# A change to a kernel

A Trainium2 kernel in raw Bass. Each change is traced through the code before it is run; then its result is given, and at the end why.

## The inputs

From the reference program:

~~~python
D_MODEL = 1024
BATCH = 1
SEQ = 256
DEPTH = 2
MEM_LEN = 256
XA_HEADS = 4
XA_HEAD_DIM = D_MODEL // XA_HEADS
D_FF = 256 * ((8 * D_MODEL // 3 + 255) // 256)
BRANCH_W = D_MODEL // 2
S5_GROUP = 16
S5_GROUPS = BRANCH_W // S5_GROUP
S5_STATE = 64
LRU_HEADS = 8
LRU_HEAD_DIM = BRANCH_W // LRU_HEADS
LRU_CONV = 4
LRU_C = 8.0
RW_HEAD_DIM = 64
RW_HEADS = BRANCH_W // RW_HEAD_DIM
RW_DECAY_RANK = 64
RW_A_RANK = 64
RW_GATE_RANK = 128
RW_COLS = 3 * BRANCH_W + RW_DECAY_RANK + RW_A_RANK + RW_GATE_RANK
N_BRANCH = 3
IN_COLS = BRANCH_W + 2 * BRANCH_W + RW_COLS + N_BRANCH * D_MODEL
IN_SPLITS = [BRANCH_W, 2 * BRANCH_W, 3 * BRANCH_W, 3 * BRANCH_W + RW_COLS]
RW_SPLITS = [BRANCH_W, 2 * BRANCH_W, 3 * BRANCH_W, 3 * BRANCH_W + RW_DECAY_RANK,
             3 * BRANCH_W + RW_DECAY_RANK + RW_A_RANK]
ALPHA = (2 * DEPTH) ** 0.25
BETA = (8 * DEPTH) ** -0.25
LN_EPS = 1e-5
RW_GN_EPS = 64e-5
kernel_name = "hybrid_s5_rglru_rwkv7_deepnorm_trunk"
~~~

The reference program's inputs, by name, type and shape:

~~~text
x: float32 [1, 256, 1024]
mem: float32 [1, 256, 1024]
ffn1_wg: float32 [2, 1024, 2816]
ffn1_wu: float32 [2, 1024, 2816]
ffn1_wd: float32 [2, 2816, 1024]
ln1_g: float32 [2, 1024]
ln1_b: float32 [2, 1024]
w_in: float32 [2, 1024, 6400]
s5_lam_re: float32 [2, 32, 64]
s5_lam_im: float32 [2, 32, 64]
s5_log_dt: float32 [2, 32]
s5_b_re: float32 [2, 32, 64, 16]
s5_b_im: float32 [2, 32, 64, 16]
s5_c_re: float32 [2, 32, 16, 64]
s5_c_im: float32 [2, 32, 16, 64]
s5_d: float32 [2, 512]
s5_glu_w1: float32 [2, 512, 1024]
s5_glu_w2: float32 [2, 512, 1024]
lru_conv_w: float32 [2, 4, 512]
lru_conv_b: float32 [2, 512]
lru_wa: float32 [2, 8, 64, 64]
lru_ba: float32 [2, 512]
lru_wx: float32 [2, 8, 64, 64]
lru_bx: float32 [2, 512]
lru_lambda: float32 [2, 512]
lru_w_out: float32 [2, 512, 1024]
rw_mu: float32 [2, 1792]
rw_w0: float32 [2, 512]
rw_w_up: float32 [2, 64, 512]
rw_a0: float32 [2, 512]
rw_a_up: float32 [2, 64, 512]
rw_g_up: float32 [2, 128, 512]
rw_k_k: float32 [2, 512]
rw_k_a: float32 [2, 512]
rw_r_k: float32 [2, 8, 64]
rw_ln_g: float32 [2, 512]
rw_ln_b: float32 [2, 512]
rw_w_out: float32 [2, 512, 1024]
mix_w_out: float32 [2, 1024, 1024]
ln2_g: float32 [2, 1024]
ln2_b: float32 [2, 1024]
xa_wq: float32 [2, 1024, 1024]
xa_wkv: float32 [2, 1024, 2048]
xa_wo: float32 [2, 1024, 1024]
ln3_g: float32 [2, 1024]
ln3_b: float32 [2, 1024]
ffn2_wg: float32 [2, 1024, 2816]
ffn2_wu: float32 [2, 1024, 2816]
ffn2_wd: float32 [2, 2816, 1024]
ln4_g: float32 [2, 1024]
ln4_b: float32 [2, 1024]
~~~

## The kernel

This version passes the check below. Parts that the changes do not touch are left out, as marked.

~~~python
from contextlib import ExitStack
import concourse.bass as bass
import numpy as np
from concourse import mybir
ALU = mybir.AluOpType
ACT = mybir.ActivationFunctionType
AX = mybir.AxisListType
F32 = mybir.dt.float32
F32R = mybir.dt.float32r
P = 128
D = 1024
T = 256
# ... lines 13 to 19 left out
NT = T // P
# ... lines 21 to 51 left out
    at, where = start, {}
# ... lines 53 to 107 left out
PIECES = [(kind, j, m) for kind, j in PLAN if kind not in NOT_WEIGHTS for m in range(2)]
# ... lines 109 to 120 left out
ROTA_AT = {x: n for n, x in enumerate(ROTA)}
ZORD = [x[1] for x in PLAN if x[0] == "z"]
def trunk(nc, io, consts, out):
    with ExitStack() as ctx:
# ... lines 125 to 135 left out
        def sem(name, n=None):
            s = nc.alloc_semaphore(name)
            per_layer[s.name] = n
            return s
        def at(s, n):
            return s, layer[0] * per_layer[s.name] + n
# ... lines 142 to 144 left out
        xtok_t, _ = sb("x_tok", NT * D)
# ... lines 146 to 173 left out
        HALF_PI, TINY, GNE, NEG_HALF, LNE, ONE, ZERO = (ccol(k) for k in range(7))
# ... lines 175 to 178 left out
        xtok = view(xtok_t, 0, NT, D)
# ... lines 180 to 199 left out
        vm = view(reg_r, 6144, 2, D)
# ... lines 201 to 207 left out
        memtok = view(reg_z, LX_AT, 2, D)
# ... lines 209 to 232 left out
        lnbc = view(work, 0, 2, D)
# ... lines 234 to 247 left out
        mtmp = view(reg_a, 4096, NW, T)
        col = {}
        used = [0]
        def small_cols(name, n):
# ... lines 252 to 260 stand in the diff
        ang, rnd, phi, s1, c1, aab = (small_cols(n, NS) for n in ("ang", "rnd", "phi", "s1", "c1", "aab"))
        nre, nim, fr, fi, t1, t2 = (small_cols(n, NS) for n in ("nre", "nim", "fr", "fi", "t1", "t2"))
        lbr, rho2, fr1, fi1 = (small_cols(n, NS) for n in ("lbr", "rho2", "fr1", "fi1"))
        dt_raw = small_cols("dt_raw", 2)
        u_, w_, w2_, pl = (small_cols(n, NW) for n in ("u", "w", "w2", "pl"))
        sp8, sp8n, omka, alam = (small_cols(n, NW) for n in ("sp8", "sp8n", "omka", "alam"))
        pC = small_cols("pC", NQ).rearrange("p (t c) -> p t c", t=NW)
        kkn = small_cols("kkn", 2 * NT * NW)
        nmax, rsum, rinv = (small_cols(n, 2 * XH) for n in ("nmax", "rsum", "rinv"))
        assert used[0] <= 512
        banks = [ctx.enter_context(nc.psum_tensor(f"bank{b}", [P, 512], F32)) for b in range(4)]
        upper = ctx.enter_context(nc.psum_tensor("banks4to7", [P, 2048], F32))
        banks += [upper[:, 512 * b:512 * b + 512] for b in range(4)]
# ... lines 274 to 279 left out
        def rota(kind, j, b=0):
# ... lines 281 to 292 left out
        s_piece = sem("piece_multiplied", len(PIECES))
# ... lines 294 to 310 left out
        s_h = sem("hidden_done", NF)
        s_lny = sem("ln_residual_read", 8)
        s_lnv = sem("ln_variance", 8)
        s_lnr = sem("ln_rstd", 8)
        s_lnb = sem("ln_bias", 4)
# ... lines 316 to 323 stand in the diff
        s_xg = sem("x_tok_gain_applied", 14)
        s_xgd = sem("x_tok_scaled_by_dve", 2)
        s_p1 = sem("prep_dve", 4)
        s_p2 = sem("prep_act", 6)
        s_p3 = sem("prep_pool", 6)
# ... lines 329 to 392 left out
        s_mean = sem("rwkv_mean", 1)
        s_yc = sem("rwkv_centred", 1)
        s_ysq = sem("rwkv_centred_squared", 1)
        s_var = sem("rwkv_variance", 1)
        s_gnr = sem("rwkv_std", 1)
        s_yrw = sem("rwkv_gated", 1)
# ... lines 399 to 405 stand in the diff
        s_kv = sem("memory_kv_evac", 8)
        s_memT = sem("memory_turned", 4)
        s_memTe = sem("memory_turned_evac", 4)
        s_q = sem("q_evac", 4)
        s_sc = sem("scores", 4)
# ... lines 411 to 457 left out
        def source(l, kind, j, m):
            def rows(w, k0, nk, c0, n):
                part = w[l, bass.ds(k0 * P, nk * P), bass.ds(c0, n)]
# ... lines 461 to 464 left out
            if kind in ("d0", "d1", "mix", "wo"):
                w = {"d0": "ffn1_wd", "d1": "ffn2_wd", "mix": "mix_w_out", "wo": "xa_wo"}[kind]
                return rows(io[w], j * 2 + m, 1, 0, D)
            if kind == "v":
                return rows(io["xa_wkv"], ND // 2 * m, ND // 2, D + 256 * j, 256)
            w, c0 = {"g0": ("ffn1_wg", 0), "u0": ("ffn1_wu", 0), "g1": ("ffn2_wg", 0), "u1": ("ffn2_wu", 0),
                     "z": ("w_in", 0), "gate": ("w_in", GATE0), "k": ("xa_wkv", 0),
                     "q": ("xa_wq", 0)}[kind]
            return rows(io[w], 0, ND, j * 256 + (c0 + P * m), P)
        def slot(ring, i, nk, cols):
            return ring[:, i * PIECE:i * PIECE + nk * cols].rearrange("p (k n) -> p k n", k=nk)
        def number(kind, j, m, l=None):
# ... lines 477 to 483 left out
        def hi_flat(f):
            return ring_hi[:, (f % SPLIT) * PIECE:(f % SPLIT + 1) * PIECE]
        def split_index(kind, j, m=1, ahead=0, l=None, further=True):
            i = min(SPLIT_AT[number(kind, j, m, l)] + ahead, len(SPLITS) - 1)
# ... lines 488 to 493 stand in the diff
            eng.wait_ge(*at(s_piece, INDEX[(kind, j, 1)] + 1))
        class Steps:
            def __init__(self, eng, chain):
                self.eng, self.chain, self.n = eng, chain, {}
            def mark(self, ins, s):
                ins.then_inc(s, 1)
                self.n[s.name] = self.n.get(s.name, 0) + 1
                return self.n[s.name]
            def then(self, ins, s=None):
                s = s or self.chain
                self.eng.wait_ge(s, self.mark(ins, s))
        block = ctx.enter_context(nc.Block())
        @block.sync
        def _(sp):
            sp.dma_start(cst[:, 0:P], consts[:, 0:P]).then_inc(s_pre, 16)
            for t in range(NT):
                sp.dma_start(xtok[:, t, :], io["x"][0, t * P:(t + 1) * P, :]).then_inc(s_prex[t], 16)
            def parameters(l):
# ... lines 512 to 516 left out
                for name, (r0, n) in PCOL_A.items():
                    if name == "log_dt":
                        a = io["s5_log_dt"][l].rearrange("(s g) -> s g", g=2)
                        out.append((dt_raw[r0:r0 + n, :], a, s_par))
                        continue
# ... lines 522 to 524 left out
                    elif name == "conv_w":
# ... lines 526 to 533 left out
                for par in range(2):
                    for g, name in enumerate(("lru_wa", "lru_wx")):
                        out.append((view(wgate, 512 * g, NW, P)[C * par:C * par + C, :, C * par:C * par + C],
                                    io[name][l].rearrange("(t h) i j -> h i t j", h=2)[par], s_raw))
                for g, name in enumerate(("s5_b_re", "s5_b_im")):
# ... lines 539 to 541 left out
                for g, name in enumerate(("s5_c_re", "s5_c_im")):
# ... lines 543 to 547 left out
            def piece(l, n):
                kind, j, m = PIECES[n]
                n += l * len(PIECES)
                if n >= RAW:
                    sp.wait_ge(s_piece, n - RAW + 1)
                src, nk, cols = source(l, kind, j, m)
                sp.dma_start(slot(raw, n % RAW, nk, cols), src).then_inc(s_w[n % RAW], 16)
            for l in range(L):
                params = parameters(l)
                if l == 0:
# ... lines 558 to 562 left out
                    for n in range(RAW, len(PIECES)):
                        piece(0, n)
                        for dst, src, s in params[:13 if n < RAW + 2 else 4]:
                            sp.dma_start(dst, src).then_inc(s, 16)
                        del params[:13 if n < RAW + 2 else 4]
                else:
                    for n in range(len(PIECES)):
                        piece(l, n)
                        for dst, src, s in params[4 * n:4 * n + 4]:
                            sp.dma_start(dst, src).then_inc(s, 16)
            for t in range(NT):
                sp.wait_ge(s_last[t], 1)
                sp.dma_start(out[0, t * P:(t + 1) * P, :], xtok[:, t, :]).then_inc(s_out, 16)
            sp.wait_ge(s_out, 16 * NT)
        @block.tensor
        def _(pe):
            mm = nc.tensor.matmul
            def claim(kind, j, b=0):
# ... lines 581 to 583 left out
                elif layer[0]:
# ... lines 585 to 593 left out
            def mm3(o, a, b, first, last, **kw):
                mm(o, a[0], b[0], start=first, stop=False, **kw)
                mm(o, a[0], b[1], start=False, stop=False, **kw)
                return mm(o, a[1], b[0], start=False, stop=last, **kw)
            def half_chunk(kind, j, m, src, ready=None):
                if kind in PLAIN:
# ... lines 600 to 602 left out
                    for c in range(2):
                        for k in range(NW):
                            last = mm(o[:, c * T:(c + 1) * T], w[:, k, c * P:(c + 1) * P], src[:, k, :],
                                      start=(k == 0), stop=(k == NW - 1))
                elif kind in WIDE:
# ... lines 608 to 611 left out
                    for k in range(ND):
                        mm(both, hi[:, k, :], xT_both[:, :, k, :], start=(k == 0), stop=(k == ND - 1), skip_group_check=True)
                    lo = take(kind, j, m)[1]
                    for k in range(ND):
                        last = mm(o[:, 0:T], lo[:, k, :], src[0][:, k, :], start=False, stop=(k == ND - 1),
                                  skip_group_check=True)
                else:
# ... lines 619 to 622 left out
                    for i, k in enumerate(range(ND) if kind == "k" else (4, 5, 0, 1, 6, 7, 2, 3)):
                        if ready is not None and i % 2 == 0:
                            ready(k // 2)
                        last = mm3(o[:, m * T:(m + 1) * T], [x[:, k, :] for x in w], [x[:, k, :] for x in src],
                                   i == 0, i == ND - 1)
                last.then_inc(s_piece, 1)
            def first_chunk(kind, j, n):
                order, wide = (4, 5, 6, 7, 0, 1, 2, 3), kind in WIDE
                ws, os = [], []
                for m in range(2):
# ... lines 633 to 635 left out
                    ws.append(take(kind, j, m))
                    for i, k in enumerate(order):
                        if m == 0 and i % 2 == 0:
                            if n is None:
                                pe.wait_ge(s_preA if k < 4 else s_preD, k // 2 % 2 + 1)
                            elif k < 4:
# ... lines 642 to 644 left out
                        for w in ws[m]:
                            mm(os[m][0], w[:, k, :], xT[0][:, k, :], start=((wide or m == 0) and i == 0 and w is ws[m][0]),
                               stop=(wide and i == ND - 1 and w is ws[m][1]), skip_group_check=True)
                for m in range(2):
                    for i, k in enumerate(order):
                        if m == 0 and i % 2 == 0:
                            if n is None:
                                pe.wait_ge(s_preX, i // 2 + 1)
                            elif k < 4:
# ... lines 654 to 656 left out
                        last = mm(os[m][1], ws[m][0][:, k, :], xT[1][:, k, :], start=False,
                                  stop=(i == ND - 1), skip_group_check=True)
                    last.then_inc(s_piece, 1)
            def by_channel(kind, j, src, ready=None):
                half_chunk(kind, j, 0, src, ready)
                half_chunk(kind, j, 1, src)
            def token_piece(kind, j, m, src, first):
                w = take(kind, j, m)
                for t in range(NT):
                    for h in range(2):
                        last = mm3(banks[4 + 2 * t + h][:, :], [x[:, held(kind, j) + m, t * P:(t + 1) * P] for x in src],
                                   [x[:, 0, 512 * h:512 * (h + 1)] for x in w], first and m == 0, False)
                last.then_inc(s_piece, 1)
            def by_token(kind, j, src, first, last_chunk):
                if last_chunk:
                    return token_last(kind, j, src)
                for m in range(2):
# ... lines 674 to 688 stand in the diff
                        if kind == "g0" and j == 0 and layer[0] == 0:
                            first_chunk(kind, j, None)
                            pe.wait_ge(s_cst, 16)
                        elif kind[0] == "g" and j == 0:
                            first_chunk(kind, j, 2 if i else -1)
                        else:
                            by_channel(kind, j, xT)
                    elif kind == "cT":
                        turn_bc("cT", (0, 1))
                    elif kind == "rowsT":
# ... lines 699 to 704 left out
                    else:
                        if j == 0 and (i or layer[0]):
                            pe.wait_ge(*at(s_lny, 3 * NT * i))
                        pe.wait_ge(*at(s_hl, i * (NF // 2) + j + 1))
                        by_token(kind, j, hT, j == 0, j == NF // 2 - 1)
            def ln_turn(n, between=None):
                def turn(t, d):
# ... lines 712 to 727 stand in the diff
                for b in bs:
                    o, src = claim(kind, 0, b), (c_bd if kind == "cT" else b_bd)[b]
                    pe.wait_ge(*at(s_p3, b + 1 + (2 if kind == "bT" else 0)))
                    for t in range(NW):
                        last = nc.tensor.transpose(o[:, t * P:(t + 1) * P], src[:, t, :], ident)
                    last.then_inc(s_bcT, 1)
            def s5_k0():
                o = claim("k0", 0)
                for t in range(NW):
                    for i in range(2):
                        for q in range(4):
                            c = slice(32 * q, 32 * q + 32)
                            last = mm(o[c, 32 * t:32 * t + 32], b_bd[i][:, t, c], view(cT, 512 * i, NW, P)[:, t, c],
                                      start=(t == 0 and i == 0), stop=(i == 1), skip_group_check=True)
                last.then_inc(s_k0, 1)
            pe.wait_ge(s_pre, 16)
            for t in range(NT):
                pe.wait_ge(s_prex[t], 16)
                for b in (2, 3, 0, 1):
                    for d in (2 * b, 2 * b + 1):
                        last = nc.tensor.transpose(banks[4 + b][:, (d % 2) * T + t * P:(d % 2) * T + (t + 1) * P],
                                                   xtok[:, t, d * P:(d + 1) * P], ident)
# ... lines 750 to 753 left out
            for l in range(L):
# ... lines 755 to 764 left out
                def s5_in(t):
                    if t == 0:
                        pe.wait_ge(*at(s_z, 2))
                        pe.wait_ge(*at(s_bce, 6))
                        pe.wait_ge(*at(s_lny, 2))
                    else:
                        pe.wait_ge(*at(s_fwd, 2 * t))
                    for i in range(2):
                        for j, w in enumerate((bT1, bT)):
# ... lines 774 to 779 left out
                def s5_out(t):
# ... lines 781 to 785 left out
                    def term(j, at_k, n, w, c, i, stop=False):
                        for q in range(4):
                            r = slice(32 * q, 32 * q + 32)
                            last = mm(o[r, j, at_k:at_k + n], w[:, t, r], s5n[t % 2][q % 2][:, c, q // 2, i, 0:n],
                                      start=False, stop=stop, skip_group_check=True)
                        return last
                    for q in range(4):
                        r = slice(32 * q, 32 * q + 32)
                        mm(o[r, 0, :], k0T[r, t, :], zu2[r, t, :, 0], start=True, stop=False, skip_group_check=True)
# ... lines 795 to 806 left out
                for step in (("in", 1), None, ("out", 0), ("in", 2), None, ("out", 1), ("in", 3), None, ("out", 2), None):
# ... lines 808 to 810 left out
                    if step is None:
                        continue
# ... lines 813 to 960 left out
                for i in range(5):
# ... lines 962 to 970 left out
                    kind, j, src = fill[i]
# ... lines 972 to 990 left out
                for c in range(NC):
# ... lines 992 to 1024 left out
                    for h in range(8):
# ... lines 1026 to 1029 left out
                        last = mm(o, SV[:, c, h, :], G[:, 2 * q + par, C:P], start=(t == 0), stop=(c == 0),
                                  skip_group_check=True)
                    if c >= 1:
                        for h in range(8):
                            t, par = h // 2, h % 2
                            r = slice(C * par, C * par + C)
                            last = mm(banks[5 - par][r, 256 + t * C:256 + (t + 1) * C], S0[c % 2][r, t, :],
                                      AR[r, t, c, 1, :], start=False, stop=True, skip_group_check=True)
# ... lines 1038 to 1049 left out
                last.then_inc(s_mean, 1)
                def memory_values(j):
                    o = claim("v", j)
                    for m in range(2):
                        w = take("v", j, m)
                        for t in range(2):
                            for k in range(ND // 2):
                                last = mm3(o[:, t * 256:(t + 1) * 256],
                                           [x[:, ND // 2 * m + k, t * P:(t + 1) * P] for x in memT],
                                           [x[:, k, :] for x in w], m == 0 and t == 0 and k == 0,
                                           m == 1 and k == ND // 2 - 1, skip_group_check=True)
                        last.then_inc(s_piece, 1)
# ... lines 1062 to 1136 left out
        def _(act):
            st = Steps(act, c_act)
            def f(o, i, func, **kw):
                return nc.scalar.activation(o, i, func, **kw)
            hi_at = [0]
            def hi_to(kind, j, m=1, ahead=0, l=None, further=True):
                while hi_at[0] <= split_index(kind, j, m, ahead, l, further):
                    i = hi_at[0]
                    if i >= SPLIT:
                        act.wait_ge(s_piece, SPLITS[i - SPLIT] + 1)
# ... lines 1147 to 1149 left out
            def normalise(n, t):
                if t == 1:
                    act.wait_ge(*at(s_lnc, n + 1))
                    act.wait_ge(*at(s_lnr, NT * n + 2))
                    x = xtok[:, 1, 0:512]
# ... lines 1155 to 1161 stand in the diff
                        ins = f(o[:, d, :], bank(4 + b, 2, T)[:, d % 2, :], ACT.Identity, scale=pc(f"ln{n}_g", d),
                                bias=pc(f"ln{n}_b", d))
                    return ins
                for b in range(2):
                    act.wait_ge(*at(s_lnT, 5 * n + 4 + b))
# ... lines 1167 to 1173 left out
            def hidden_hi(i, j):
                hi_to(f"u{i}", j, 1, ahead=2)
                act.wait_ge(*at(s_h, i * (NF // 2) + j + 1))
                if j >= HELD:
                    done_chunk(act, f"d{i}", j - HELD)
                at_j = held("d", j)
                st.mark(f(hT[0][:, at_j:at_j + 2, :].rearrange("p a t -> p (a t)"), htmp[j % 2], ACT.Copy), s_hh)
            def rotation(q, *piece):
                act.wait_ge(*at(s_rot, 4 * q + 1))
                sl = slice(8 * q, 8 * q + 8)
                st.mark(f(sinT[:, sl, :], rot[0], ACT.Sin, scale=float(np.pi)), s_rots)
                hi_to(*piece)
                act.wait_ge(*at(s_rot, 4 * q + 2))
                st.mark(f(cosT[:, sl, :], rot[1], ACT.Sin, scale=-float(np.pi), bias=HALF_PI), s_rots)
# ... lines 1188 to 1190 left out
            for l in range(L):
                layer[0] = l
                def prep1():
# ... lines 1194 to 1196 left out
                    st.mark(f(u_, alam, ACT.Exp, scale=-1.0), s_p2)
                def prep2():
                    act.wait_ge(*at(s_p1, 2))
                    st.mark(f(rho, xr, ACT.Exp), s_p2)
                    st.mark(f(th, xr, ACT.Tanh, scale=0.5), s_p2)
                def prep3():
                    act.wait_ge(*at(s_p1, 3))
                    st.mark(f(s1, ang, ACT.Sin, scale=0.5), s_p2)
                    st.mark(f(c1, aab, ACT.Sin, scale=-0.5, bias=HALF_PI), s_p2)
                def prep_evac(kind, bs):
                    for b in bs:
# ... lines 1208 to 1211 left out
                        else:
                            ins = f(view(cT, 512 * b, 512), o, ACT.Copy, scale=-1.0 if b else 1.0)
                            if b == 0:
                                ins = f(cN[0].rearrange("p t c -> p (t c)"), o, ACT.Copy, scale=-1.0)
# ... lines 1216 to 1225 left out
                def ln_weights(n):
# ... lines 1227 to 1231 left out
                    for k, x in enumerate("gb"):
                        act.dma_start(lnbc[:, k, :], io[f"ln{n + 1}_{x}"][l].unsqueeze(0).to_broadcast([P, D]))\
# ... lines 1234 to 1247 left out
                for j in ZORD:
                    hi_to("z", j, ahead=1)
                    done_chunk(act, "z", j)
# ... lines 1251 to 1262 left out
                for g in range(2):
                    act.wait_ge(*at(s_lora, g + 1))
                    for t in range(NW):
                        st.mark(f((sw, ra)[g][:, t, :], bank(4 + 2 * g + t // 2, 2, T)[:, t % 2, :], ACT.Sigmoid,
                                  bias=pc("a0" if g else "w0", t)), s_lora_a)
                def gate_evac(j):
                    done_chunk(act, "gate", j)
# ... lines 1270 to 1277 left out
                for t in range(NW):
                    st.mark(f(rk[:, t, :], rk[:, t, :], ACT.Copy, scale=pc("r_k", t)), s_rks)
                act.wait_ge(*at(s_dec, 1))
                st.mark(f(eN, dec, ACT.Exp, scale=EDEC), s_exp)
                st.mark(f(eP, sw, ACT.Exp, scale=-EDEC), s_exp)
                st.mark(f(eC, dec, ACT.Exp, scale=-EDEC), s_exp)
# ... lines 1284 to 1293 left out
                def glu_sigmoid(j):
                    for b in range(2):
                        act.wait_ge(*at(s_piece, INDEX[("w2", j, b)] + 1))
# ... lines 1297 to 1307 left out
                for g in range(2):
                    act.wait_ge(*at(s_lg, g + 1))
                    for t in range(NW):
                        st.mark(f((a_, gi_)[g][:, t, :], bank(4 + 2 * g + t // 2, 2, T)[:, t % 2, :], ACT.Sigmoid,
                                  bias=pc("bx" if g else "ba", t)), s_lga)
# ... lines 1313 to 1343 left out
                for c in range(NC):
# ... lines 1345 to 1351 left out
                    if c == 0:
                        done_chunk(act, "lru", 1)
# ... lines 1354 to 1362 left out
                def k_evac(j):
                    done_chunk(act, "k", j)
                    st.mark(f(kmT[:, 2 * j:2 * j + 2, :], bank(rota("k", j), 2, M), ACT.Copy), s_kv)
                def v_evac(j):
                    done_chunk(act, "v", j)
# ... lines 1368 to 1375 left out
                for h in range(2):
                    ins = f(wk[2][:, 2 * h:2 * h + 2, :], bank(6 + h, 2, T), ACT.Sqrt, bias=GNE, scale=1.0 / C)
# ... lines 1378 to 1405 left out
                def softmax_exp(h):
                    act.wait_ge(*at(s_mx, h + 1))
                    for t in range(NT):
                        k = NT * h + t
                        ins = f(attn_p[:, h, t, :], banks[rota("attn", h)][:, t * M:(t + 1) * M], ACT.Exp, bias=nmax[:, k:k + 1],
                                scale=1.0 / 16.0, accum_out=rsum[:, k:k + 1])
                    st.mark(ins, s_ex2)
                def q_evac(j):
                    done_chunk(act, "q", j)
# ... lines 1415 to 1467 left out
        def _(dve):
            st = Steps(dve, c_dve)
            v = nc.vector
            tt, ts, stt = v.tensor_tensor, v.tensor_scalar, v.scalar_tensor_tensor
            lo_at = [0]
            def lo_to(kind, j, m=1, ahead=0, l=None, further=True):
                while lo_at[0] <= split_index(kind, j, m, ahead, l, further):
                    i = lo_at[0]
                    if LO_AT[SPLITS[i]][0] == "dve":
                        dve.wait_ge(s_hi, i + 1)
                        n = SPLITS[i]
                        st.mark(tt(lo_flat(n), raw_flat(n), hi_flat(i), ALU.subtract), s_lo["dve"])
                    lo_at[0] += 1
# ... lines 1481 to 1501 stand in the diff
                if not (n == 3 and layer[0] == L - 1):
                    x = xtok[:, 1, 0:512]
                    st.mark(ts(x, x, mv[1][:, 0:1], None, ALU.subtract), s_lnc)
                for piece in within:
                    lo_to(*piece, further=False)
                dve.wait_ge(*at(s_lnr, NT * n + NT))
# ... lines 1508 to 1515 stand in the diff
                                 ALU.mult, ALU.add)
                    return ins
                for piece in between:
                    lo_to(*piece, further=False)
# ... lines 1520 to 1524 left out
                for b in range(2, 4):
                    sl = slice(2 * b, 2 * b + 2)
                    st.then(affine(xf, b))
                    st.mark(tt(xT[1][:, sl, :], xf[:, sl, :], xT[0][:, sl, :], ALU.subtract), s_xTd)
            def add_halves(kind, j, m, o):
                dve.wait_ge(*at(s_piece, INDEX[(kind, j, m)] + 1))
# ... lines 1531 to 1559 left out
            for b in (2, 3, 0, 1):
# ... lines 1561 to 1565 left out
                tt(xT[1][:, sl, :], bank(4 + b, 2, T), xT[0][:, sl, :], ALU.subtract).then_inc(s_preX, 1)
            def prep():
# ... lines 1568 to 1572 left out
                st.then(stt(alam, lam, -1.0, lam, ALU.mult, ALU.max), s_p1)
            def angle_reduced():
# ... lines 1575 to 1578 left out
                st.then(ts(rnd, ang, 1.0 / TWO_PI, MAGIC, ALU.mult, ALU.add))
                st.then(ts(rnd, rnd, MAGIC, None, ALU.subtract))
            def angle_parts():
                for part in (PI_A, PI_B, PI_C):
                    st.then(stt(ang, rnd, -part, ang, ALU.mult, ALU.add))
                st.then(stt(aab, ang, -1.0, ang, ALU.mult, ALU.max), s_p1)
                st.then(ts(phi, ang, 2.0 / TWO_PI, None, ALU.mult))
            def softplus_argument():
                dve.wait_ge(*at(s_p2, 2))
                st.then(ts(w_, u_, 2.0, None, ALU.add))
# ... lines 1589 to 1591 left out
                st.then(ts(pl, w2_, 1.0 / 19.0, None, ALU.mult))
            def softplus_series(first, end):
                for k in range(first, end, -2):
                    st.then(stt(pl, pl, 1.0 / k, w2_, ALU.add, ALU.mult))
            def softplus_result():
                lam = pc("lam", 0, NW)
                st.then(stt(pl, pl, 1.0, w_, ALU.add, ALU.mult))
                st.then(ts(u_, lam, -1.0, 0.0, ALU.mult, ALU.max))
                st.then(stt(pl, pl, 2.0, u_, ALU.mult, ALU.add))
                v.tensor_scalar(sp8, pl, 8.0, None, ALU.mult)
                v.tensor_scalar(sp8n, pl, -8.0, None, ALU.mult)
                st.then(ts(omka, pc("k_a", 0, NW), -1.0, 1.0, ALU.mult, ALU.add))
            def pole_less_one():
                dve.wait_ge(*at(s_p2, 6))
                st.then(stt(em, rho, 1.0, th, ALU.add, ALU.mult))
                st.then(tt(t1, s1, s1, ALU.mult))
                st.then(ts(t2, t1, -2.0, 1.0, ALU.mult, ALU.add))
                st.then(tt(t2, em, t2, ALU.mult))
                st.then(stt(nre, t1, -2.0, t2, ALU.mult, ALU.add))
            def pole_imaginary():
                st.then(stt(t1, s1, 2.0, c1, ALU.mult, ALU.mult))
                st.then(tt(nim, rho, t1, ALU.mult))
                st.then(ts(lbr, nre, 1.0, None, ALU.add))
# ... lines 1615 to 1627 left out
            def factor_imaginary():
# ... lines 1629 to 1631 left out
                st.then(tt(t1, t1, t2, ALU.subtract))
                st.then(tt(fi, t1, den, ALU.mult))
            def factor_next():
                st.then(tt(t1, fr, lbr, ALU.mult))
                st.then(tt(t2, fi, nim, ALU.mult))
                st.then(tt(fr1, t1, t2, ALU.subtract))
# ... lines 1638 to 1644 left out
            def turns_fraction():
                st.then(tt(rot[0], rot[0], rot[1], ALU.subtract), s_rot)
            def turns_size():
                st.then(stt(rot[1], rot[0], -1.0, rot[0], ALU.mult, ALU.max), s_rot)
# ... lines 1649 to 1710 left out
            for l in range(L):
# ... lines 1712 to 1716 left out
                def s5_half(t, b, piece):
                    sl = slice(4 * t + b, 4 * t + b + 3, 2)
                    cs, sn = (x[:, sl, :].unsqueeze(2).to_broadcast([P, 2, 2, H]) for x in (cosT, sinT))
                    src = upper[:, :].rearrange("p (h b c) -> p h b c", h=2, b=2)[:, :, b, 0:T]\
# ... lines 1721 to 1842 left out
                def merge(k):
# ... lines 1844 to 1846 left out
                    if k < 4:
                        dve.wait_ge(*at(s_gact, k + 1))
                        dve.wait_ge(*at(s_glu, k + 1))
                        done_chunk(dve, "w1", j)
# ... lines 1851 to 1855 left out
                    done_chunk(dve, kind, j)
# ... lines 1857 to 1881 left out
                st.then(stt(th_, h_, 1.0, th_, ALU.add, ALU.mult), s_lq)
# ... lines 1883 to 1887 left out
                def masked(name, par):
                    m = const(name)[C * par:C * par + C]
                    return upper[C * par:C * par + C, 1024 - 1024 * par:2048 - 1024 * par]\
# ... lines 1891 to 1941 left out
                for c in range(NC):
# ... lines 1943 to 1947 left out
                    if c < NC - 1:
                        dve.wait_ge(*at(s_Sn, c + 1))
                        pcb = pC[:, :, c:c + 1].to_broadcast([P, NW, C])
                        src, new = bank(7, 2, NW, C)[:, 0], S0[(c + 1) % 2]
                        if c:
                            st.then(tt(new, src, S0[c % 2], ALU.add))
                            st.then(tt(new, new, pcb, ALU.mult), s_S)
                        else:
# ... lines 1956 to 1962 stand in the diff
                    sl = slice(2 * b, 2 * b + 2)
                    st.mark(tt(memT[1][:, sl, :], bank(rota("memT", 0, b), 2, M), memT[0][:, sl, :], ALU.subtract),
# ... lines 1965 to 1970 stand in the diff
                st.then(ins, s_yc)
                lo_to("k", 1)
                dve.wait_ge(*at(s_gnr, 1))
                for h in range(2):
                    st.then(v.reciprocal(sd[:, 2 * h:2 * h + 2, :], sd[:, 2 * h:2 * h + 2, :]))
                    lo_to("k", 2, h)
                st.then(tt(yc, yc, sd, ALU.mult))
                for t in range(NW):
                    ins = ts(yc[:, t, :], yc[:, t, :], pc("gn_g", t), pc("gn_b", t), ALU.mult, ALU.add)
# ... lines 1980 to 1985 left out
                def merged_lo(j):
                    dve.wait_ge(*at(s_mh, j + 1))
                    sl = slice(2 * j, 2 * j + 2)
                    st.mark(tt(merged_r[1][:, sl, :], merged[:, sl, :], merged_r[0][:, sl, :], ALU.subtract), s_ml)
# ... lines 1990 to 2004 left out
                def score_max(h):
# ... lines 2006 to 2008 left out
                    st.then(ts(nmax[:, k], nmax[:, k], -1.0 / 16.0, None, ALU.mult), s_mx)
                def normalise(h):
# ... lines 2011 to 2013 left out
                    for t in range(NT):
                        ins = ts(attn_p[:, h, t, :], attn_p[:, h, t, :], rinv[:, NT * h + t:NT * h + t + 1], None,
                                 ALU.mult)
                    st.then(ins, s_pn)
                def o_evac(h):
# ... lines 2019 to 2021 left out
                    st.mark(tt(oT[1][:, sl, :], bank(rota("attn", h), 2, T), oT[0][:, sl, :], ALU.subtract), s_oe)
# ... lines 2023 to 2049 left out
            st.then(tt(xtok[:, 1, :], xtok[:, 1, :], lnbc[:, 0, :], ALU.mult))
            tt(xtok[:, 1, :], xtok[:, 1, :], lnbc[:, 1, :], ALU.add).then_inc(s_last[1], 1)
        @block.gpsimd
        def _(pool):
# ... lines 2054 to 2056 left out
            g.memset(reg_r[:, 7296:8192], 0.0)
            g.memset(wgate[:, :], 0.0).then_inc(s_zero, 1)
            def ln(n, first=None):
                final = n == 3 and layer[0] == L - 1
                if first:
# ... lines 2062 to 2073 stand in the diff
                for b in range(2):
                    pool.wait_ge(*at(s_xTa, 2 * n + b + 1))
                    sl = slice(2 * b, 2 * b + 2)
                    st.mark(tt(xT[1][:, sl, :], xf[:, sl, :], xT[0][:, sl, :], ALU.subtract), s_xTp)
                pool.wait_ge(*at(s_xTd, 2 * n + 2))
                pool.wait_ge(*at(s_lnT, 5 * n + 5))
                for t in range(NT if n else 1):
                    st.then(tt(xtok[:, t, :], xtok[:, t, :], lnbc[:, 0, :], ALU.mult), s_xg)
                    st.then(tt(xtok[:, t, :], xtok[:, t, :], lnbc[:, 1, :], ALU.add), s_xg)
            def piece_lo(kind, j, m, l=None):
# ... lines 2084 to 2086 left out
                st.then(tt(lo_flat(n), raw_flat(n), hi_flat(i), ALU.subtract), s_lo["pool"])
            def hidden_lo(i, j):
                pool.wait_ge(*at(s_hh, i * (NF // 2) + j + 1))
                at_j = held("d", j)
                hi, lo = (x[:, at_j:at_j + 2, :].rearrange("p a t -> p (a t)") for x in hT)
                st.mark(tt(lo, htmp[j % 2], hi, ALU.subtract), s_hl)
            piece_lo("g0", 0, 0, 0)
            for l in range(L):
# ... lines 2095 to 2113 left out
                for i in range(4):
# ... lines 2115 to 2117 left out
                    st.then(tt(bt_tmp[0], bt_tmp[0], bt_tmp[1], ALU.add if i % 2 else ALU.subtract))
# ... lines 2119 to 2134 left out
                st.then(tt(o_im, c_tmp[0], c_tmp[1], ALU.subtract), s_c1)
# ... lines 2136 to 2142 left out
                st.then(tt(kkn, kkn, NEG_HALF.to_broadcast([P, 2 * NT * NW]), ALU.pow), s_nrr)
# ... lines 2144 to 2154 left out
def kernel(**inputs):
# ... lines 2156 to 2166 left out
    out = nc.dram_tensor("out_0_dram", (1, T, D), F32, kind="ExternalOutput").ap()
# ... lines 2168 to 2170 left out
~~~

## The check

Each version is built for the chip and then run in the instruction-level simulator with its race detector on. The run must end, and the outputs must be finite and agree with the reference within bounds. A version can fail by a data race, a semaphore race, a deadlock, NaN or inf, wrong values, a read of memory that it has not written, or a refusal by the build. The simulator fills memory that was never written with NaN and refuses most reads of bytes that still belong to an earlier tile.

## Change 1, to the kernel above

~~~diff
--- before.py
+++ after.py
@@ -252,9 +252,8 @@
             col[name] = small[:, used[0]:used[0] + n]
             used[0] += n
             return col[name]
-        stats = [small_cols(f"stats{t}", 12) for t in range(NT)]
+        stats = [small_cols(f"stats{t}", 12 + 12 * t) for t in range(NT)]
         mv = [small_cols(f"mv{t}", 2) for t in range(NT)]
-        vare = [small_cols(f"vare{t}", 1) for t in range(NT)]
         nbias = [small_cols(f"nbias{t}", 1) for t in range(NT)]
         rstd = [small_cols(f"rstd{t}", 1) for t in range(NT)]
         dt_, xr, rho, th, em, den = (small_cols(n, NS) for n in ("dt", "xr", "rho", "th", "em", "den"))
@@ -316,8 +315,8 @@
         s_lnc = sem("ln_second_tile_centred", 4)
         s_xha = sem("xT_hi_from_act", 8)
         s_xhd = sem("xT_hi_from_dve", 8)
-        s_lnx = sem("ln_normalised_dve", 4)
-        s_lnxa = sem("ln_normalised_act", 8)
+        s_lnx = sem("ln_normalised_dve", 8)
+        s_lnxa = sem("ln_normalised_act", 12)
         s_lnT = sem("ln_turned", 20)
         s_xTa = sem("xT_from_act", 8)
         s_xTd = sem("xT_from_dve", 8)
@@ -399,7 +398,7 @@
         s_gact = sem("gates_activated", 12)
         s_glu = sem("glu_sigmoid", 4)
         s_m = sem("merged_banks_read", 12)
-        s_acc = sem("token_banks_multiplied", 12)
+        s_acc = sem("token_columns_multiplied", 16)
         s_bonr = sem("rwkv_bonus_read", 1)
         s_dtx = sem("log_dt_rows_spread", 1)
         s_zz = sem("row_zeros_written", 2)
@@ -488,6 +487,7 @@
             if further and i + 1 < len(SPLITS) and SPLITS[i + 1] == SPLITS[i] + 1:
                 i += 1
             return i
+        LAST_COLUMNS = ((0, 0, 512), (0, 512, 512), (1, 0, 512), (1, 512, 256), (1, 768, 256))
         def held(kind, j):
             return 2 * (j % HELD) if kind[0] == "d" else 2 * j
         def done_chunk(eng, kind, j):
@@ -674,15 +674,15 @@
                     token_piece(kind, j, m, src, first)
             def token_last(kind, j, src):
                 ws = [take(kind, j, m) for m in range(2)]
-                for t in range(NT):
-                    for h in range(2):
-                        for m, w in enumerate(ws):
-                            last = mm3(banks[4 + 2 * t + h][:, :], [x[:, held(kind, j) + m, t * P:(t + 1) * P] for x in src],
-                                       [x[:, 0, 512 * h:512 * (h + 1)] for x in w], False, m == 1)
-                            if t == 1 and h == 1:
-                                last.then_inc(s_piece, 1)
-                            elif m == 1:
-                                last.then_inc(s_acc, 1)
+                for t, c0, n in LAST_COLUMNS:
+                    for m, w in enumerate(ws):
+                        last = mm3(upper[:, 1024 * t + c0:1024 * t + c0 + n],
+                                   [x[:, held(kind, j) + m, t * P:(t + 1) * P] for x in src],
+                                   [x[:, 0, c0:c0 + n] for x in w], False, m == 1, skip_group_check=True)
+                        if (t, c0, n) == LAST_COLUMNS[-1]:
+                            last.then_inc(s_piece, 1)
+                        elif m == 1:
+                            last.then_inc(s_acc, 1)
             def ffn(i):
                 for kind, j in ffn_items(i):
                     if kind[0] in "gu":
@@ -712,16 +712,18 @@
                     return nc.tensor.transpose(banks[4 + d // 2][:, (d % 2) * T + t * P:(d % 2) * T + (t + 1) * P],
                                                xtok[:, t, d * P:(d + 1) * P], ident)
                 pe.wait_ge(*at(s_lny, NT * n + NT))
-                pe.wait_ge(*at(s_lnxa, NT * n + 1))
                 for d in range(ND):
+                    if d % 4 == 0:
+                        pe.wait_ge(*at(s_lnxa, 3 * n + d // 4 + 1))
                     last = turn(0, d)
                 last.then_inc(s_lnT, 1)
                 if between:
                     between()
-                pe.wait_ge(*at(s_lnx, n + 1))
                 for b in (2, 3, 0, 1):
+                    if b >= 2:
+                        pe.wait_ge(*at(s_lnx, 2 * n + b - 1))
                     if b == 0:
-                        pe.wait_ge(*at(s_lnxa, NT * n + 2))
+                        pe.wait_ge(*at(s_lnxa, 3 * n + 3))
                     turn(1, 2 * b)
                     turn(1, 2 * b + 1).then_inc(s_lnT, 1)
             def turn_bc(kind, bs):
@@ -1155,7 +1157,9 @@
                     st.mark(f(x, x, ACT.Copy, scale=rstd[1]), s_lnxa)
                     return
                 act.wait_ge(*at(s_lnb, n + 1))
-                st.mark(f(xtok[:, 0, :], xtok[:, 0, :], ACT.Identity, scale=rstd[0], bias=nbias[0]), s_lnxa)
+                for h in range(2):
+                    x = xtok[:, 0, 512 * h:512 * h + 512]
+                    st.mark(f(x, x, ACT.Identity, scale=rstd[0], bias=nbias[0]), s_lnxa)
             def ln(n):
                 def affine(o, b):
                     for d in (2 * b, 2 * b + 1):
@@ -1481,21 +1485,25 @@
             def ln(n, kind, j, scale, after, within=(), between=(), halfway=()):
                 if n or layer[0]:
                     dve.wait_ge(*at(s_xg, max(4 * n - 2, 0)))
-                for t in range(NT):
-                    for h in range(2):
-                        if t == 0 or h == 0:
-                            dve.wait_ge(*at(s_acc, 3 * n + 2 * t + h + 1))
-                        else:
-                            done_chunk(dve, kind, j)
-                        x = xtok[:, t, 512 * h:512 * h + 512]
-                        ins = stt(x, banks[4 + 2 * t + h][:, :], scale, x, ALU.mult, ALU.add)
-                        if h == 1:
-                            st.then(ins, s_lny)
-                        else:
-                            st.then(ins)
-                        st.then(v.bn_stats(stats[t][:, 6 * h:6 * h + 6], x))
-                    st.then(v.bn_aggr(mv[t], stats[t]))
-                    st.mark(ts(vare[t], mv[t][:, 1:2], LNE, None, ALU.add), s_lnv)
+                for i, (t, c0, width) in enumerate(LAST_COLUMNS):
+                    if i < len(LAST_COLUMNS) - 1:
+                        dve.wait_ge(*at(s_acc, 4 * n + i + 1))
+                    else:
+                        done_chunk(dve, kind, j)
+                    x = xtok[:, t, c0:c0 + width]
+                    ins = stt(x, upper[:, 1024 * t + c0:1024 * t + c0 + width], scale, x, ALU.mult, ALU.add)
+                    if c0 + width == D:
+                        st.then(ins, s_lny)
+                    else:
+                        st.then(ins)
+                    group = 256 if t else 512
+                    for c in range(c0, c0 + width, group):
+                        at_c = 6 * (c // group)
+                        ins = v.bn_stats(stats[t][:, at_c:at_c + 6], xtok[:, t, c:c + group])
+                    st.then(ins)
+                    if c0 + width < D:
+                        continue
+                    st.then(v.bn_aggr(mv[t], stats[t]), s_lnv)
                     if t == 0:
                         for piece in halfway:
                             lo_to(*piece, further=False)
@@ -1508,8 +1516,9 @@
                 if n == 3 and layer[0] == L - 1:
                     st.then(ts(xtok[:, 1, :], xtok[:, 1, :], mv[1][:, 0:1], rstd[1], ALU.subtract, ALU.mult))
                     return
-                x = xtok[:, 1, 512:D]
-                st.mark(ts(x, x, mv[1][:, 0:1], rstd[1], ALU.subtract, ALU.mult), s_lnx)
+                for h in range(2):
+                    x = xtok[:, 1, 512 + 256 * h:768 + 256 * h]
+                    st.mark(ts(x, x, mv[1][:, 0:1], rstd[1], ALU.subtract, ALU.mult), s_lnx)
                 def affine(o, b):
                     for d in (2 * b, 2 * b + 1):
                         ins = ts(o[:, d, :], bank(4 + b, 2, T)[:, d % 2, :], pc(f"ln{n}_g", d), pc(f"ln{n}_b", d),
@@ -1956,7 +1965,6 @@
                             st.then(tt(new, src, pcb, ALU.mult), s_S)
                         lo_to("gate", 9 + c, 0, further=False)
                 lo_to("k", 0)
-                dve.wait_ge(*at(s_mean, 1))
                 yc, sd = wk[0], wk[2]
                 def mem_lo(b):
                     dve.wait_ge(*at(s_memTe, b + 1))
@@ -1965,6 +1973,7 @@
                             s_memTl)
                 for b in range(4):
                     mem_lo(b)
+                dve.wait_ge(*at(s_mean, 1))
                 for h in range(2):
                     ins = stt(yc[:, 2 * h:2 * h + 2, :], bank(4 + h, 2, T), -1.0 / C, yT[:, 2 * h:2 * h + 2, :],
                               ALU.mult, ALU.add)
@@ -2062,12 +2071,12 @@
                     piece_lo(*first)
                 for t in range(NT):
                     pool.wait_ge(*at(s_lnv, NT * n + t + 1))
-                    st.then(tt(rstd[t], vare[t], NEG_HALF, ALU.pow), s_lnr)
+                    st.then(g.scalar_tensor_tensor(rstd[t], mv[t][:, 1:2], LNE, NEG_HALF, ALU.add, ALU.pow), s_lnr)
                     if t == 0:
                         st.mark(g.tensor_scalar(nbias[0], mv[0][:, 0:1], rstd[0], -1.0, ALU.mult, ALU.mult), s_lnb)
                 pool.wait_ge(*at(s_lnw, 32 * (n + 1)))
                 if final:
-                    pool.wait_ge(*at(s_lnxa, NT * n + 1))
+                    pool.wait_ge(*at(s_lnxa, 3 * n + 2))
                     st.then(tt(xtok[:, 0, :], xtok[:, 0, :], lnbc[:, 0, :], ALU.mult))
                     tt(xtok[:, 0, :], xtok[:, 0, :], lnbc[:, 1, :], ALU.add).then_inc(s_last[0], 1)
                     return
~~~

### Trace

1. The diff in order.
 - Small columns: `stats1` grows from 12 to 24 and `vare` goes.
 - Semaphores: `s_lnx` 4→8, `s_lnxa` 8→12, `s_acc` 12→16 per layer.
 - `LAST_COLUMNS` is added, five blocks.
 - `token_last` walks those blocks over `upper` (banks 4 to 7), with `skip_group_check=True`.
 - `ln_turn`: finer waits on `s_lnxa` and `s_lnx`.
 - ACT `normalise(n, 0)` becomes two halves, two marks.
 - DVE `ln` walks the five blocks, and `bn_aggr` itself raises `s_lnv`.
 - The DVE normalisation of `xtok[:, 1, 512:]` becomes two quarters, two `s_lnx` marks.
 - The `s_mean` wait moves below the `mem_lo` loop.
 - Pool computes `rstd` with one `scalar_tensor_tensor` from `mv`. The final wait becomes `3 * n + 2`.

2. Does `assert used[0] <= 512` hold? S5 has 2048 states, so NS = 16. NW = 4, C = 64, NC = 4, NQ = 16, XH = 4. The sum is stats 36, mv 4, nbias 2, rstd 2, 22 names of 16 = 352, dt_raw 2, eight of 4 = 32, pC 16, kkn 16, and three of 8 = 24. The total is 486, so it holds.

3. Do the statistics cover every column? For t=0 the group is 512, so c=0 writes 0:6 and c=512 writes 6:12. For t=1 the group is 256. Block (1,0,512) writes 0:6 and 6:12, block (1,512,256) writes 12:18, and block (1,768,256) writes 18:24. All 24 columns are written before `bn_aggr`, in equal groups. The first of the pair of `bn_stats` has no increment, but the second does and DVE waits on it; the Trainium skill's PSUM page calls the VectorE queue strict FIFO. `sp8` and `sp8n` already stand that way before a chained instruction.

4. `s_acc`: blocks 0 to 3 increment on m==1, giving 4n+1 to 4n+4. The last block increments `s_piece` on both m, two pieces, as before. DVE waits `4 * n + i + 1` for i = 0..3 and `done_chunk` for i = 4. Four calls per layer (d0, mix, wo, d1) give 16. The m=0 increment in block 4 follows the last read of w[0], so freeing that raw slot is sound.

5. `s_lny` is raised at c0+width == 1024, so at blocks 1 and 4: two per call, matching `NT * n + NT`. `st.then(v.bn_aggr(...), s_lnv)` counts two per call. All printed `s_lnv` marks go through the same `Steps`, so the running count stays right in layer 1.

6. `s_lnxa`: ACT marks 2 for t=0, then 1 for t=1. PE waits 3n+1 at d=0 and 3n+2 at d=4. Transposes d=0..3 read columns 0:512, and d=4..7 read 512:1024. Before b=0 it waits 3n+3, the t=1 low half. For n=3 these are 10, 11, 12, within 12 per layer. The final Pool wait 3n+2 = 11 covers both t=0 halves.

7. `s_lnx`: for b=2, `2 * n + b - 1` is 2n+1 and d=4,5 read 512:768, the first quarter. For b=3 it is 2n+2, over 768:1024. The last layer returns before marking, and no printed later wait needs those marks.

8. Pool's new instruction: is its order of operands right? DVE uses (out, in0, scalar, in1, op0, op1), so this is (var + LNE) ** NEG_HALF, the same value as before. All operands are SBUF [P,1]. LNE stands in the same constant family as NEG_HALF, which Pool already reads. `mv[t]` is ready through `s_lnv`. A rewrite of `mv` in the next `ln` comes after the DVE wait on `s_lnr` NT*n+NT, and `nbias` precedes the `s_xg` marks DVE waits for. The Trainium skill does not say whether Pool lacks this operation, so no fault is claimed. Any use of `vare` in omitted lines cannot be seen.

9. The `s_mean` move: `mem_lo` still waits `s_memTe` before reading its bank and writing `memT[1]`. The printed reads of banks 4 and 5 into `yc` remain below the wait. `s_mean` used to arrive before any `mem_lo` ran, so it cannot depend on them, and no cycle forms. Whether `memT[1]` shares bytes with something read until then is in omitted lines.

10. Accumulation in bank 7: the first token piece opens each of banks 4 to 7 whole with start, and the last matmuls use start False. The `has_written` bits are set on all 512 columns, so both 256-column blocks add onto the partial sum. The values are right if every access is clean. How a group opened without `skip_group_check` and ended with it is treated cannot be read from these lines.

11. Which banks do the blocks name? 1024t + c0 gives block 0 = columns 0:512 (bank 4), block 1 = 512:1024 (bank 5), block 2 = 1024:1536 (bank 6), block 3 = 1536:1792 (bank 7, low half), block 4 = 1792:2048 (bank 7, high half). Each block writes all 128 partitions, hence all four quadrants.

12. Is the DVE read of block 3 ordered against the PE write of block 4? PE issues block 3's six matmuls and the last raises `s_acc` to 4n+4. It then issues block 4's six matmuls into `upper[:, 1792:2048]` with no wait between. DVE passes `wait_ge(*at(s_acc, 4 * n + 3 + 1))` and runs `stt(x, upper[:, 1536:1792], ...)`. DVE's wait for block 4, `done_chunk`, stands after that read. Nothing makes PE hold block 4 until DVE has finished, and nothing makes DVE wait for block 4 before reading block 3. Bytes are disjoint; bank and quadrants are the same.

13. Does disjointness close it? The skill's PSUM page says a TensorE write against a VectorE read on one bank × quadrant raises a collision even at disjoint columns, and that readers mostly get wrong data; the guard must be by bank, not address. Before the change each increment closed a whole bank: DVE read bank 6 while PE wrote bank 7, and bank 7 was read only after `done_chunk`. That separation is lost for bank 7 alone, in every `ln` call, the first being n=0 of layer 0. A slow DVE may dodge the overlap in time, but no edge enforces it.

14. Do the other new accesses repeat it? Transposes in `ln_turn` start after `s_lny` NT*n+NT, when all DVE reads of banks 4 to 7 are over. Blocks 0 to 2 keep one bank each.

15. Weighing: counts, columns, values and buffer sizes agree. The one fault found is PE writing the high half of bank 7 while DVE may read the low half, unordered in both directions. It is met first in the first layer norm. What remains uncertain is whether the detector judges PSUM by bank or only by bytes. The forecast is a data race of the bank-conflict kind.

Verdict before the run: it fails with a data race (chance of passing: 38 in 100).

### Result

The version was refused by the build.

~~~text
ValueError: I-18741: Engine Pool is invalid for TensorScalarPtr instruction. Must be DVE. A scalar_tensor_tensor runs only on the Vector engine (DVE), and the compiler refuses the program. Use nc.vector.scalar_tensor_tensor
  line 2177, in kernel: trunk(nc, io, consts, out)
  line 2061, in trunk: @block.gpsimd
  line 2146, in _: ln(0, ("z", ZORD[0], 0))
  line 2074, in ln: st.then(g.scalar_tensor_tensor(rstd[t], mv[t][:, 1:2], LNE, NEG_HALF, ALU.add, ALU.pow), s_lnr)
~~~

## Trying a fix

The message says that the build refuses a `scalar_tensor_tensor` on Pool, because that instruction runs only on DVE. Its last frame is the line in `ln` under `@block.gpsimd` that change 1 wrote: `g.scalar_tensor_tensor(rstd[t], mv[t][:, 1:2], LNE, NEG_HALF, ALU.add, ALU.pow)`. The call is refused at the first `ln(0, ...)`, before anything runs. Step 8 checked its operands and left its engine open. The old line was a `tensor_tensor` power on Pool, with `LNE` added earlier on DVE into `vare[t]`. A repair can form the same value with instructions that Pool has. Two chained `tt` calls do so, an add and then a power, with `rstd[t]` holding the sum. This keeps `vare` and the DVE addition away, as the change intended; using the DVE form would move the power back to DVE. No other printed Pool line calls `scalar_tensor_tensor`.

~~~diff
--- before.py
+++ after.py
@@ -2072,5 +2072,6 @@
                 for t in range(NT):
                     pool.wait_ge(*at(s_lnv, NT * n + t + 1))
-                    st.then(g.scalar_tensor_tensor(rstd[t], mv[t][:, 1:2], LNE, NEG_HALF, ALU.add, ALU.pow), s_lnr)
+                    st.then(tt(rstd[t], mv[t][:, 1:2], LNE, ALU.add))
+                    st.then(tt(rstd[t], rstd[t], NEG_HALF, ALU.pow), s_lnr)
                     if t == 0:
                         st.mark(g.tensor_scalar(nbias[0], mv[0][:, 0:1], rstd[0], -1.0, ALU.mult, ALU.mult), s_lnb)
~~~

Both operations are Pool `tt` forms on [P, 1] columns. The first `then` orders the sum before the power, and `s_lnr` still rises once per tile, so readers of `rstd[t]` never take the sum. The added increment falls on Pool's own chain, which `Steps` counts. The risk is the fault of steps 11 to 13, bank 7 read in its low half while PE writes its high half, which the refusal has hidden. It weighs heavily if the detector judges by bank. Chance of passing: 57 in 100.

The patched version stopped with an error in the simulator.

~~~text
RuntimeError: Attempt to read from psum tensor banks4to7 but that data is in the middle of an accumulation group. 
~~~

### A second try, on top of the first

The first fault is gone: the build passes, and a second fault that it hid now shows. The message is a read of `banks4to7`, the tensor under `upper`, inside an open accumulation group; it gives no line or columns. Steps 11 to 13 name the likely read. After block (1, 512, 256) raises `s_acc` to 4n+4, PE starts block (1, 768, 256) in the same bank 7, whose m = 0 matmuls do not stop, while DVE reads columns 1536:1792. Step 10 left a second possibility: `token_piece` opens each group checked, and `token_last` ends it with `skip_group_check=True`, which may leave it open. Both come from splitting the last bank. A repair must end each bank as one checked group before DVE reads it. Ordering PE behind DVE would leave step 10's doubt, so bank 7 becomes one block, and `s_acc` returns to three raises per call.

~~~diff
--- before.py
+++ after.py
@@ -399,5 +399,5 @@
         s_glu = sem("glu_sigmoid", 4)
         s_m = sem("merged_banks_read", 12)
-        s_acc = sem("token_columns_multiplied", 16)
+        s_acc = sem("token_columns_multiplied", 12)
         s_bonr = sem("rwkv_bonus_read", 1)
         s_dtx = sem("log_dt_rows_spread", 1)
@@ -488,5 +488,5 @@
                 i += 1
             return i
-        LAST_COLUMNS = ((0, 0, 512), (0, 512, 512), (1, 0, 512), (1, 512, 256), (1, 768, 256))
+        LAST_COLUMNS = ((0, 0, 512), (0, 512, 512), (1, 0, 512), (1, 512, 512))
         def held(kind, j):
             return 2 * (j % HELD) if kind[0] == "d" else 2 * j
@@ -679,5 +679,5 @@
                         last = mm3(upper[:, 1024 * t + c0:1024 * t + c0 + n],
                                    [x[:, held(kind, j) + m, t * P:(t + 1) * P] for x in src],
-                                   [x[:, 0, c0:c0 + n] for x in w], False, m == 1, skip_group_check=True)
+                                   [x[:, 0, c0:c0 + n] for x in w], False, m == 1)
                         if (t, c0, n) == LAST_COLUMNS[-1]:
                             last.then_inc(s_piece, 1)
@@ -1488,5 +1488,5 @@
                 for i, (t, c0, width) in enumerate(LAST_COLUMNS):
                     if i < len(LAST_COLUMNS) - 1:
-                        dve.wait_ge(*at(s_acc, 4 * n + i + 1))
+                        dve.wait_ge(*at(s_acc, 3 * n + i + 1))
                     else:
                         done_chunk(dve, kind, j)
~~~

Each block now covers one bank, ends its group with a checked stop, and is read only after its increment or, for bank 7, after `done_chunk`. Four calls give 12 raises of `s_acc`, matching `3 * n + i + 1`. `s_lny` and `s_lnv` still rise twice per call, and the 256-column statistics still fill `stats1`. The risks left are the moved `s_mean` wait, which rests partly on omitted lines, and the unequal increments in the layer norm; both look sound. Chance of passing: 85 in 100.

The patched version passed the check.

The run confirms the two `tt` calls on Pool and the whole-bank blocks; the patched version was not run on a chip. It cures the fault, giving up the split of bank 7. Dropping `skip_group_check` was not tested alone. Three corrections to the tries. The DVE form would not move the power "back to DVE": before the change Pool ran `tt(rstd[t], vare[t], NEG_HALF, ALU.pow)`. "Both come from splitting the last bank" is too wide: the flag stood on all five blocks. "A repair must end each bank as one checked group" is too strict: `s5_k0` in the passing kernel carries `skip_group_check=True` on all its matmuls.

## Why change 1 failed

The rule comes from the build's own message: a `scalar_tensor_tensor` belongs to DVE. Before the change Pool ran only the power, as a `tensor_tensor`. A pointer scalar on Pool is not the fault, since `g.tensor_scalar(nbias[0], mv[0][:, 0:1], rstd[0], -1.0, ALU.mult, ALU.mult)` takes one and stands in the passing version.

The second fault has its own rules: by its message the simulator refuses a read in the middle of an accumulation group, and on a chip no matmul may be writing the same bank and quadrant while DVE reads it. The Trainium skill's PSUM page allows a synchronised read of a partial sum, but asks for a guard by bank and quadrant when TensorE writes and VectorE reads. Before the change `s_acc` rose only after a whole bank, and DVE read bank 7 after `done_chunk`. The runs do not tell whether the simulator stopped at the split bank or at a group left open by `skip_group_check=True`; the last patch removed both. The overlap in bank 7 is a fault whichever it was.

On a chip. The build refuses this version, so no program exists and nothing reaches a chip.

The trace in hindsight. Step 8 reached the deciding line and let it go. It checked operand order, value, memory and readiness, then wrote "so no fault is claimed" on whether Pool has the operation, and step 15 left that doubt out. The verdict was right that the version fails but named a data race instead of a refusal by the build. The printed code gave a warning, though not a proof: `stt` is bound to `v.scalar_tensor_tensor` inside the DVE block, while the printed Pool code has only `tt`, `g.tensor_scalar` and `g.memset` as compute calls.

Step 3 leans on FIFO order for the first `bn_stats`, together with DVE's wait on the increment of the second, and that is sound. The skill's VectorE page adds a measurement on the chip: one intervening DVE instruction removes the stale read, and here the second `bn_stats` stands between.

Steps 12 and 13 hold for bank 7. Once the build passed, the simulator stopped at a read of `banks4to7`, with a message about an open accumulation group and not about a race. Step 10 had left open how a group opened without `skip_group_check` and ended with it is handled, and the runs do not part the two. In the patched version DVE reads bank 7 only after `done_chunk`, and every group that `token_last` ends is checked.

To carry over. When a change fuses two instructions on Pool, settle whether Pool has that operation at all before tracing its operands; a `scalar_tensor_tensor` belongs to DVE only. If nothing printed shows the operation on that engine, carry the doubt into the forecast. A refusal by the build can hide a second fault, so finish the trace of PSUM banks too.
